# A change to a kernel

A Trainium2 kernel in raw Bass. Each change is traced through the code before it is run; then its result is given, and at the end why.

## The inputs

From the reference program:

~~~python
D_MODEL = 1024
BATCH = 1
SEQ = 256
DEPTH = 2
BLOCK = 128
EPS = 1e-6
ROPE_BASE = 10000.0
MLA_HEADS = 8
MLA_NOPE = 64
MLA_ROPE = 32
MLA_V = 64
MLA_Q_RANK = 384
MLA_KV_RANK = 256
RET_HEADS = 8
RET_DK = 64
RET_DV = 128
SWA_HEADS = 16
SWA_KV_HEADS = 2
SWA_DIM = 64
WINDOW = 128
SB_HEADS = 8
SB_DIM = 64
D_FF = 3584
N_EXPERTS = 8
TOP_K = 2
MOE_BLOCK = 256
AB_SPLITS = (MLA_Q_RANK, MLA_KV_RANK, MLA_ROPE, RET_HEADS * RET_DK, RET_HEADS * RET_DK, RET_HEADS * RET_DV, RET_HEADS * RET_DV)
AB_IN = sum(AB_SPLITS)
AB_MIX = MLA_HEADS * MLA_V + RET_HEADS * RET_DV
CD_SPLITS = (SWA_HEADS * SWA_DIM, SWA_KV_HEADS * SWA_DIM, SWA_KV_HEADS * SWA_DIM, SB_HEADS * SB_DIM, SB_HEADS * SB_DIM, SB_HEADS * SB_DIM)
CD_IN = sum(CD_SPLITS)
CD_MIX = SWA_HEADS * SWA_DIM + SB_HEADS * SB_DIM
kernel_name = "hybrid_mla_retention_swa_stickbreak_moe"
_drawn_inputs = setup_inputs
def setup_inputs(seed: int = 0) -> dict:
    key = jax.random.key(seed)
    ks = iter(jax.random.split(key, 32))
    NE = (DEPTH + 1) // 2
    NO = DEPTH // 2
    def w(shape, fan_in):
        return jax.random.normal(next(ks), shape, jnp.float32) * (fan_in ** -0.5)
    def gain(shape):
        return 1.0 + 0.02 * jax.random.normal(next(ks), shape, jnp.float32)
    return {
        'x': jax.random.normal(next(ks), (BATCH, SEQ, D_MODEL), jnp.float32),
        'ab_norm': gain((NE, D_MODEL)),
        'ab_w_in': w((NE, D_MODEL, AB_IN), D_MODEL),
        'mla_q_norm': gain((NE, MLA_Q_RANK)),
        'mla_w_uq': w((NE, MLA_Q_RANK, MLA_HEADS * (MLA_NOPE + MLA_ROPE)), MLA_Q_RANK),
        'mla_kv_norm': gain((NE, MLA_KV_RANK)),
        'mla_w_ukv': w((NE, MLA_KV_RANK, MLA_HEADS * (MLA_NOPE + MLA_V)), MLA_KV_RANK),
        'ret_gn': gain((NE, RET_HEADS * RET_DV)),
        'ab_w_out': w((NE, AB_MIX, D_MODEL), AB_MIX),
        'ffn_norm': gain((NE, D_MODEL)),
        'ffn_w_gate': w((NE, D_MODEL, D_FF), D_MODEL),
        'ffn_w_up': w((NE, D_MODEL, D_FF), D_MODEL),
        'ffn_w_down': w((NE, D_FF, D_MODEL), D_FF),
        'cd_norm': gain((NO, D_MODEL)),
        'cd_w_in': w((NO, D_MODEL, CD_IN), D_MODEL),
        'swa_sinks': 0.5 * jax.random.normal(next(ks), (NO, SWA_HEADS), jnp.float32),
        'cd_w_out': w((NO, CD_MIX, D_MODEL), CD_MIX),
        'moe_norm': gain((NO, D_MODEL)),
        'moe_router': w((NO, D_MODEL, N_EXPERTS), D_MODEL),
        'moe_w_gate': w((NO, N_EXPERTS, D_MODEL, D_FF), D_MODEL),
        'moe_w_up': w((NO, N_EXPERTS, D_MODEL, D_FF), D_MODEL),
        'moe_w_down': w((NO, N_EXPERTS, D_FF, D_MODEL), D_FF),
        'final_norm': gain((D_MODEL,)),
    }
def setup_inputs(seed=0):
    import zlib
    import numpy as np
    out = dict(_drawn_inputs(seed))
    spreads = {}
    factors = {'mla_q_norm': 8.0,
     'mla_kv_norm': 3.275,
     'ret_gn': 3.955,
     'cd_norm': 3.147,
     'swa_sinks': 26.665,
     'final_norm': 7.989,
     'ffn_norm': 3.0,
     'moe_norm': 4.513}
    for name, (base, spread) in spreads.items():
        noise = np.random.default_rng([zlib.crc32(name.encode()), seed]).standard_normal(out[name].shape)
        drawn = base * np.exp(spread * noise) if base else spread * noise
        out[name] = __import__('jax').numpy.asarray(drawn.astype(out[name].dtype))
    for name, factor in factors.items():
        out[name] = (out[name] * factor).astype(out[name].dtype)
    return out
~~~

## The kernel

This version passes the check below. Parts that the changes do not touch are left out, as marked.

~~~python
from contextlib import ExitStack
import concourse.bass as bass
from concourse import mybir
F32 = mybir.dt.float32
F32R = mybir.dt.float32r
I32 = mybir.dt.int32
ALU = mybir.AluOpType
ACT = mybir.ActivationFunctionType
AX = mybir.AxisListType.X
P = 128
TB = 2
D = 1024
# ... lines 13 to 15 left out
Q_RANK, KV_RANK, ROPE = 384, 256, 32
RET_H, RET_DK, RET_DV = 8, 64, 128
AB_IN = 3744
A_KV, A_KR, A_RQK, A_RV, A_RG = 384, 640, 672, 1696, 2720
# ... lines 20 to 31 left out
IN_CH = 8
UNIT = 1024
NBUF = 4
SLOT = 2048
SLOT_BYTES = SLOT * 4
U_AB_IN = 0
U_AB_OUT = U_AB_IN + 4 * IN_CH
U_FFN = U_AB_OUT + KM
U_CD_IN = U_FFN + 12 * NFC
U_CD_OUT = U_CD_IN + 4 * IN_CH
# ... lines 42 to 58 left out
def trunk(nc, x, consts, decay_t, ab_w_in, w_uq, w_ukv, ab_w_out, f_gate, f_up, f_down,
          cd_w_in, cd_w_out, router, m_gate, m_up, m_down, moe_gain, final_gain, out):
    with ExitStack() as ctx:
# ... lines 62 to 68 left out
        ARENA = CONST_OFF + (CONST_BYTES + 63) // 64 * 64 + 1024
# ... lines 70 to 77 left out
        w_hi = place("w_hi", [P, NBUF, UNIT], F32R, at=SPLIT_AT)
        w_lo = place("w_lo", [P, NBUF, UNIT], F32R, at=SPLIT_AT + 16384)
# ... lines 80 to 88 left out
        rT = place("rT", [P, 8, 256], at=ARENA + 16384)
        proj = place("proj", [P, TB, AB_IN], at=ARENA + 24576)
        mix = place("mix", [P, TB, MIX], at=ARENA + 54528)
        latT = place("latT", [P, 5, 256], at=ARENA + 66816)
        rope_t = place("rope_t", [P, 1024], at=ARENA + 71936)
        gn_t = place("gn_t", [P, 256], at=ARENA + 76032)
        assert ARENA + 77056 <= 229344 - base
        decay = place("decay", [P, RET_H, 256], at=XT_AT)
# ... lines 97 to 113 left out
        mix1 = place("mix1", [P, TB, MIX], at=ARENA + 54528)
        sb_buf = [[place(f"sb_{n}{i}", [P, 384], at=SPLIT_AT + 1536 * (3 * j + i)) for i in range(3)]
                  for j, n in enumerate(("abs", "sp", "t", "a"))]
        xe_hi = place("xe_hi", [P, KD, CAP], F32R, at=XT_AT)
        xe_lo = place("xe_lo", [P, KD, CAP], F32R, at=XT_AT + 8192)
        eh = [place(f"eh{i}", [P, FC], at=ARENA + 2048 * i) for i in range(2)]
        hT_hi = place("hT_hi", [P, 4, CAP], F32R, at=ARENA + 4096)
        hT_lo = place("hT_lo", [P, 4, CAP], F32R, at=ARENA + 6144)
        g_moe_row = place("g_moe_row", [P, D], at=XT_AT + 12288)
        y_hi = place("y_hi", [P, D], F32R, at=ARENA + 8192)
        y_lo = place("y_lo", [P, D], F32R, at=XT_AT + 4096)
        gate_sums = place("gate_sums", [P, 256], at=CONST_OFF + 4 * CONST_AT["cos_m"] // 32 * 32 + 32)
        pick = place("pick", [P, TB, CAP], at=ARENA + 12288)
        pick_g = place("pick_g", [P, TB, CAP], at=ARENA + 13312)
        pickT = place("pickT", [P, TB, P], F32R, at=ARENA + 14336)
        rt = place("rt", [P, 1024], at=ARENA + 15360)
        cnt_i = place("cnt_i", [P, 2], I32, at=ARENA + 19456)
        fgain = place("fgain", [P, D], at=CONST_OFF + 4 * CONST_AT["causal"])
        router_sb = place("router_sb", [P, KD, NE], at=SMALL + 768)
        ss, rms, rstd = small[:, 0:2], small[:, 2:4], small[:, 4:6]
        ss4, rs4, ri4 = small[:, 8:12], small[:, 12:16], small[:, 16:20]
        mx, nm, sm = small[:, 20:52], small[:, 52:84], small[:, 84:116]
        snk, rsm = small[:, 116:148], small[:, 148:180]
        pb = [ctx.enter_context(nc.psum_tensor(f"bank{i}", [P, 512], F32))[:, :] for i in range(8)]
        def sem(name):
            return ctx.enter_context(nc.semaphore(name))
        slot_full = [sem(f"slot_full{s}") for s in range(MOE_SLOTS)]
        hi_ready, split_ready, unit_used = (sem(n) for n in ("hi_ready", "split_ready", "unit_used"))
        dve_step, act_step = sem("dve_step"), sem("act_step")
        tables_in = sem("tables_in")
        consts_in, x_in, decay_in, router_in, gain_in, g_moe_in, rows_scaled, out_done = (
            sem(n) for n in ("consts_in", "x_in", "decay_in", "router_in", "gain_in", "g_moe_in", "rows_scaled",
                             "out_done"))
        sq_done, rms_done, rstd_done, xn_done, xT_banked, xT_hi_done, xT_done, h_done = (
            sem(n) for n in ("sq_done", "rms_done", "rstd_done", "xn_done", "xT_banked", "xT_hi_done",
                             "xT_done", "h_done"))
# ... lines 150 to 158 stand in the diff
            sem(n) for n in ("s_banked", "nm_done", "exp_done", "pT_banked", "pT_done", "pv_done"))
        mla_out = sem("mla_out")
        ret_banked, ret_decayed, ret_out, gn_var, gn_sd, gn_out = (
            sem(n) for n in ("ret_banked", "ret_decayed", "ret_out", "gn_var", "gn_sd", "gn_out"))
        f_silu, f_prod, f_hi_done, f_lo_done = (
            sem(n) for n in ("f_silu", "f_prod", "f_hi_done", "f_lo_done"))
        kdup_done, cT_banked, cT_act, cT_dve, sink_in, sink_exp, swa_out = (
            sem(n) for n in ("kdup_done", "cT_banked", "cT_act", "cT_dve", "sink_in", "sink_exp", "swa_out"))
        z_banked, ln_done, sp_done, acc_banked, t_done, a_done, sb_pv = (
            sem(n) for n in ("z_banked", "ln_done", "sp_done", "acc_banked", "t_done", "a_done",
                             "sb_pv"))
        sb_out = sem("sb_out")
        logits_banked, shifted, exp_logits, sel_done, pos_banked, count_done, moe_done = (
            sem(n) for n in ("logits_banked", "shifted", "exp_logits", "sel_done", "pos_banked", "count_done",
                             "moe_done"))
        pick_done, y_hi_done, pickT_done = (sem(n) for n in ("pick_done", "y_hi_done", "pickT_done"))
        prep_done, gather_banked, gather_hi, gathered, pgt_banked, pgt_done, e_silu, e_prod, h_banked, \
            hT_done, hT_lo_done, y_done, sc_banked, sc_done = (
                sem("e_" + n) for n in ("prep", "gather_banked", "gather_hi", "gathered", "pgt_banked",
                                        "pgt_done", "silu", "prod", "h_banked", "hT", "hT_lo", "y",
                                        "sc_banked", "sc_done"))
        posm = rt[:, 0:16].rearrange("p (e t) -> p e t", t=TB)
        gate = rt[:, 16:32].rearrange("p (e t) -> p e t", t=TB)
        place_gate = rt[:, 440:441]
        class Steps:
            def __init__(self, sem, eng=None):
                self.sem, self.n, self.eng = sem, 0, eng
            def __call__(self, ins):
                self.n += 1
                ins.then_inc(self.sem, 1)
            def settle(self):
                self.eng.wait_ge(self.sem, self.n)
        vs, as_ = Steps(dve_step), Steps(act_step)
        def f32(ap):
            return ap.bitcast(F32)
        def bc(ap, n, at=1):
# ... lines 195 to 197 left out
        def mm3(out_, a_hi, a_lo, b_hi, b_lo, first, last, **kw):
            nc.tensor.matmul(out_, a_hi, b_hi, start=first, stop=False, **kw)
            nc.tensor.matmul(out_, a_hi, b_lo, start=False, stop=False, **kw)
            return nc.tensor.matmul(out_, a_lo, b_hi, start=False, stop=last, **kw)
        def hi_unit(act, src, buf, width, full, unit):
            act.wait_ge(*full)
            act.wait_ge(unit_used, unit + 1)
            nc.scalar.activation(w_hi[:, buf, 0:width], src, ACT.Copy).then_inc(hi_ready, 1)
# ... lines 206 to 209 left out
        class InProj:
            def __init__(self, layer, w, cols, dst, unit0, loads0):
                self.layer, self.cols, self.dst, self.unit0 = layer, cols, dst, unit0
                self.width = cols // IN_CH
# ... lines 214 to 223 left out
            def evac(self, act, i, jj):
                act.wait_ge(unit_used, self.unit0 + 8 * i + 4 * jj + 4 + NBUF)
                for tb in range(TB):
                    ins = nc.scalar.activation(
                        self.dst[:, tb, bass.ds(i * (2 * self.width) + jj * self.width, self.width)],
                        pb[2 * jj + tb][:, 0:self.width], ACT.Copy, scale=rstd[:, tb:tb + 1])
                ins.then_inc(proj_done, 1)
            def act(self, act):
# ... lines 232 to 234 left out
                with act.Fori(0, IN_CH // 2 - 1) as i:
# ... lines 236 to 239 left out
                n = IN_CH // 2 - 1
# ... lines 241 to 248 left out
            def dve(self, dve):
# ... lines 250 to 252 left out
                with dve.Fori(1, IN_CH // 2) as i:
                    for jj in range(2):
                        self.lo(dve, i, jj)
            def pe(self, pe):
                w = self.width
                with pe.Fori(0, IN_CH // 2) as i:
                    for jj in range(2):
                        pe.wait_ge(proj_done, IN_CH * self.layer + 2 * i + jj + 1)
                        for u in range(4):
# ... lines 262 to 271 left out
                            ins.then_inc(unit_used, 1)
# ... lines 273 to 277 left out
            def loads_rest(self, sp):
                with sp.Fori(1, IN_CH // 2) as i:
# ... lines 280 to 283 left out
        ab = InProj(0, ab_w_in, AB_IN, proj, U_AB_IN, 0)
        cd = InProj(1, cd_w_in, CD_IN, proj1, U_CD_IN, 12)
        def sums_of_squares(act, use, by_block):
# ... lines 287 to 292 left out
            nc.scalar.activation(rms, ss, ACT.Sqrt, bias=const("eps", 0, 1), scale=1.0 / D).then_inc(rms_done, 1)
        def inverse_rms(dve, use):
            dve.wait_ge(rms_done, use + 1)
            nc.vector.reciprocal(rstd, rms).then_inc(rstd_done, 1)
        def turned_act(act, use, gain, dst):
            for k in range(KD):
                act.wait_ge(xT_banked, 4 * use + k // 2 + 1)
                nc.scalar.activation(dst[:, k, :], norm_bank(use, k), ACT.Copy,
                                     scale=const(gain, k, k + 1)).then_inc(xT_hi_done, 1)
        def turned_dve(dve, use, gain):
            for k in range(KD):
                dve.wait_ge(xT_hi_done, KD * use + (k // 2) * 2 + 2)
                nc.vector.scalar_tensor_tensor(
                    out=xT_lo[:, k, :], in0=norm_bank(use, k), scalar=const(gain, k, k + 1),
                    in1=f32(xT_hi[:, k, :]), op0=ALU.mult, op1=ALU.subtract).then_inc(xT_done, 1)
# ... lines 308 to 325 left out
        def mix_pe(pe, layer, src):
# ... lines 327 to 339 left out
            unit0 = U_CD_OUT if layer else U_AB_OUT
            for k in range(KM):
                pe.wait_ge(mixT_done, KM * layer + k + 1)
                pe.wait_ge(split_ready, unit0 + k + 1)
                for tb in range(TB):
                    for n in range(2):
                        t = slice(tb * P, tb * P + P)
                        w = slice(n * 512, n * 512 + 512)
                        ins = mm3(pb[2 * tb + n], mixT_hi[:, k, t], mixT_lo[:, k, t],
                                  w_hi[:, k % NBUF, w], w_lo[:, k % NBUF, w], k == 0, k == KM - 1)
                ins.then_inc(unit_used, 1)
# ... lines 351 to 356 left out
        def mix_act(act, layer, gain):
            def out_hi(k):
                s, before = OUT_SLOTS[layer][k // 2], OUT_BEFORE[layer][k // 2]
                hi_unit(act, out_src(layer, k), k % NBUF, UNIT, (slot_full[s], 16 * (before + 1)),
                        (U_CD_OUT if layer else U_AB_OUT) + k)
            out_hi(0)
            out_hi(1)
            for b in range(6):
                act.wait_ge(mixT_banked, 6 * layer + b + 1)
                for k in (2 * b, 2 * b + 1):
                    nc.scalar.activation(mixT_hi[:, k, :], pb[MIX_BANKS[b]][:, (k % 2) * 256:(k % 2) * 256 + 256],
                                         ACT.Copy, scale=const(gain, k, k + 1)).then_inc(mixT_hi_done, 1)
# ... lines 369 to 371 left out
        def mix_dve(dve, layer, gain, before_sums):
            unit0 = U_CD_OUT if layer else U_AB_OUT
            def out_lo(k):
                lo_unit(dve, out_src(layer, k), k % NBUF, UNIT, unit0 + k)
            out_lo(0)
            out_lo(1)
            for b in range(6):
                dve.wait_ge(mixT_hi_done, KM * layer + 2 * b + 2)
                for k in (2 * b, 2 * b + 1):
                    nc.vector.scalar_tensor_tensor(
                        out=mixT_lo[:, k, :], in0=pb[MIX_BANKS[b]][:, (k % 2) * 256:(k % 2) * 256 + 256],
                        scalar=const(gain, k, k + 1), in1=f32(mixT_hi[:, k, :]), op0=ALU.mult,
# ... lines 384 to 388 left out
            dve.wait_ge(unit_used, unit0 + KM + NBUF)
# ... lines 390 to 395 left out
        class Softmax:
            def __init__(self, heads, first, q, k, v, bias, coef, sinks, turn_banks, out_at):
                self.turn_banks = turn_banks
                self.heads, self.first, self.q, self.k, self.v = heads, first, q, k, v
# ... lines 400 to 424 left out
            def pe_step(self, pe, i):
                if i < self.heads:
                    self.scores(pe, i)
                if 1 <= i <= self.heads:
                    self.turn(pe, i - 1)
                if 2 <= i < self.heads + 2:
                    self.values(pe, i - 2)
            def dve_step(self, dve, i):
                if i < self.heads:
                    self.maximum(dve, i)
                if 1 <= i <= self.heads and self.turned_by_dve(i - 1):
                    self.turned_ready(dve, i - 1)
                    nc.vector.tensor_copy(pT_sb[(i - 1) % 2], self.turned_bank(i - 1)).then_inc(pT_done, 1)
            def maximum(self, dve, i):
# ... lines 439 to 442 left out
                vs(nc.vector.scalar_tensor_tensor(out=s_sb[i % 2], in0=self.bias, scalar=self.coef(i),
                                                  in1=pb[i % 2][:, 0:384], op0=ALU.mult, op1=ALU.add))
                vs.settle()
                vs(nc.vector.tensor_reduce(mx[:, 2 * i:2 * i + 1], s_sb[i % 2][:, 0:P], AX, ALU.max))
                vs(nc.vector.tensor_reduce(mx[:, 2 * i + 1:2 * i + 2], s_sb[i % 2][:, P:384], AX, ALU.max))
                vs.settle()
                m = mx[:, 2 * i:2 * i + 2]
                if self.sinks is None:
                    ins = nc.vector.tensor_scalar(nm[:, 2 * i:2 * i + 2], m, -1.0, None, ALU.mult)
                else:
                    ins = nc.vector.tensor_scalar(nm[:, 2 * i:2 * i + 2], m, self.sinks[:, i:i + 1], -1.0,
                                                  ALU.max, ALU.mult)
                ins.then_inc(nm_done, 1)
            def act_step(self, act, i):
                if i < self.heads:
# ... lines 458 to 465 left out
                if 1 <= i <= self.heads and not self.turned_by_dve(i - 1):
                    self.turned_ready(act, i - 1)
                    nc.scalar.activation(pT_sb[(i - 1) % 2], self.turned_bank(i - 1), ACT.Copy).then_inc(pT_done, 1)
            def turned_by_dve(self, i):
                return self is swa and i % 4 in DVE_TURNS
            def turned_bank(self, i):
                return pb[self.turn_banks[i % len(self.turn_banks)]][:, 0:384]
            def turned_ready(self, eng, i):
                n = self.first + i
                eng.wait_ge(pT_banked, n + 1)
                if n >= 2:
                    eng.wait_ge(pv_done, n - 1)
        def quad_at(bank, i):
            return tuple(bank[:, tb * 256 + (i % 4) * 64:tb * 256 + (i % 4) * 64 + 64] for tb in range(TB))
        DVE_TURNS = (0, 2)
        def half_rows(i):
            return slice((i % 2) * 64, (i % 2) * 64 + 64)
        QK_BANKS = (2, 7)
        MLA_BANKS = (7, 3)
        mla = Softmax(MLA_H, 0, lambda i: qT[0:MLA_D, i, :], lambda i: kT[0:MLA_D, i, :],
                      lambda i, t: kvh[:, t, i * 128 + NOPE:i * 128 + 128], const("causal"), lambda i: 1.0, None, (2,),
                      lambda i: quad_at(pb[MLA_BANKS[i // 4]], i))
        swa = Softmax(SWA_H, MLA_H, lambda i: cT[half_rows(i), i // 2, :],
                      lambda i: cT[half_rows(i), 8 + i // 8, :],
                      lambda i, t: proj1[:, t, C_SV + (i // 8) * 64:C_SV + (i // 8) * 64 + 64], const("dist"),
                      lambda i: -2.0 ** (-8.0 * (i + 1) / SWA_H), const("sinks"), (2,),
                      lambda i: quad_at(pb[3 + i // 4 % 2], i))
        def l0_act(act):
            act.wait_ge(proj_done, IN_CH + 2)
            for tb in range(TB):
                as_(nc.scalar.activation(mix[:, tb, 0:Q_RANK], proj[:, tb, 0:Q_RANK], ACT.Square,
                                         accum_out=ss4[:, tb:tb + 1]))
                as_(nc.scalar.activation(mix[:, tb, Q_RANK:A_KR], proj[:, tb, A_KV:A_KR], ACT.Square,
                                         accum_out=ss4[:, 2 + tb:3 + tb]))
            as_.settle()
            nc.scalar.activation(rs4[:, 0:2], ss4[:, 0:2], ACT.Sqrt, bias=const("eps", 0, 1),
                                 scale=1.0 / Q_RANK).then_inc(lat_rms, 1)
            nc.scalar.activation(rs4[:, 2:4], ss4[:, 2:4], ACT.Sqrt, bias=const("eps", 0, 1),
                                 scale=1.0 / KV_RANK).then_inc(lat_rms, 1)
            for tb in range(TB):
# ... lines 506 to 527 stand in the diff
                    kcat[:, tb, :].rearrange("p (h d) -> p h d", d=MLA_D)[:, :, 0:NOPE],
                    kvh[:, tb, :].rearrange("p (h d) -> p h d", d=128)[:, :, 0:NOPE], ACT.Copy)
            ins.then_inc(nope_done, 1)
            for dst, banked, done, scale in ((qT, q_banked, qT_done, MLA_D ** -0.5), (kT, k_banked, kT_done, 1.0)):
                for part in range(2):
                    act.wait_ge(banked, part + 1)
                    for b in range(2):
                        i = 4 * part + 2 * b
                        ins = nc.scalar.activation(dst[0:MLA_D, i:i + 2, :].rearrange("p h t -> p (h t)"),
                                                   pb[QK_BANKS[b]][0:MLA_D, :], ACT.Copy, scale=scale)
                    ins.then_inc(done, 1)
            for i in range(MLA_H + 1):
                mla.act_step(act, i)
                if i == 3:
                    act.wait_ge(gn_var, 1)
                    nc.scalar.activation(gn_t[:, 128:144],
                                         gn_t[:, 96:128].rearrange("p (g s) -> p g s", s=2)[:, :, 1], ACT.Sqrt,
                                         bias=const("eps", 0, 1)).then_inc(gn_sd, 1)
        def rope(x_, cos, sin, half, a, b, out_, heads=None):
            vs(nc.vector.tensor_tensor(a, x_, cos, ALU.mult))
            vs(nc.vector.tensor_tensor(b[:, :, 0:half], x_[:, :, half:2 * half], sin[:, :, 0:half], ALU.mult))
            vs(nc.vector.tensor_tensor(b[:, :, half:2 * half], x_[:, :, 0:half], sin[:, :, half:2 * half],
                                       ALU.mult))
            vs.settle()
            if heads is not None:
# ... lines 553 to 572 stand in the diff
                           bc(const("cos_r", 64 * tb, 64 * tb + 64), 16), bc(const("sin_r", 64 * tb, 64 * tb + 64), 16),
                           32, rqk[:, tb, :].rearrange("p (h d) -> p h d", d=64),
                           rope_t.rearrange("p (h d) -> p h d", d=64),
                           rqk[:, tb, :].rearrange("p (h d) -> p h d", d=64))
                ins.then_inc(rqk_done, 1)
                dve.wait_ge(rqk_done, tb + 1)
            rot_r(0)
            rot_r(1)
            for tb in range(TB):
                ins = rope(proj[:, tb, A_KR:A_RQK].unsqueeze(1), bc(const("cos_m", 32 * tb, 32 * tb + 32), 1),
                           bc(const("sin_m", 32 * tb, 32 * tb + 32), 1), 16, t3[:, 2 * tb:2 * tb + 1, :],
                           t3[:, 2 * tb + 1:2 * tb + 2, :],
                           kcat[:, tb, :].rearrange("p (h d) -> p h d", d=MLA_D)[:, :, NOPE:MLA_D], heads=MLA_H)
                ins.then_inc(kcat_done, 1)
                dve.wait_ge(kcat_done, tb + 1)
            dve.wait_ge(qh_done, 1)
            for tb in range(TB):
                xq = qh[:, tb, :].rearrange("p (h d) -> p h d", d=MLA_D)[:, :, NOPE:MLA_D]
                ins = rope(xq, bc(const("cos_m", 32 * tb, 32 * tb + 32), 8),
# ... lines 592 to 604 stand in the diff
                if i >= 2:
                    dve.wait_ge(ret_out, i - 1)
                nc.vector.tensor_tensor(s_sb[i % 2][:, 0:256], pb[i % 2][:, 0:256], decay[:, i, :],
                                        ALU.mult).then_inc(ret_decayed, 1)
                nc.vector.tensor_tensor(s_sb[i % 2][:, 256:384], pb[i % 2][:, 256:384], decay[:, i, 0:P],
# ... lines 610 to 624 stand in the diff
                    vs(nc.vector.reciprocal(gn_t[:, 144:160], gn_t[:, 128:144]))
                    vs.settle()
                for g in range(g0, g0 + 4):
                    tb, i = groups[g]
                    nc.vector.tensor_scalar(mix[:, tb, 512 + i * P:512 + i * P + P], ret_o(g),
                                            gn_t[:, 96 + 2 * g:97 + 2 * g], gn_t[:, 144 + g:145 + g],
                                            ALU.subtract, ALU.mult).then_inc(gn_out, 1)
            def gated(tb):
                dve.wait_ge(gn_out, RET_H * (tb + 1))
                dve.wait_ge(silu_rg, TB)
                ins = nc.vector.tensor_tensor(mix[:, tb, 512:MIX], mix[:, tb, 512:MIX], proj[:, tb, A_RG:AB_IN],
                                              ALU.mult)
                vs(ins)
            def mla_quad(m):
                dve.wait_ge(pv_done, 4 * m + 4)
                vs(nc.vector.reciprocal(rsm[:, 8 * m:8 * m + 8], sm[:, 8 * m:8 * m + 8]))
                vs.settle()
                r2 = rsm[:, 8 * m:8 * m + 8].rearrange("p (h t) -> p h t", t=TB)
                for tb in range(TB):
                    ins = nc.vector.tensor_tensor(
                        mix[:, tb, 256 * m:256 * m + 256].rearrange("p (h d) -> p h d", d=64),
# ... lines 646 to 666 stand in the diff
            for nh in range(2):
                pe.wait_ge(slot_full[4 + nh], 16)
                for tb in range(TB):
                    for k in range(3):
                        ins = nc.tensor.matmul(pb[3 + 2 * nh + tb][:, 0:384], latT[:, k, tb * P:tb * P + P],
                                               ring[4 + nh][:, k * 384:k * 384 + 384], start=k == 0, stop=k == 2)
            ins.then_inc(qkv_banked, 1)
            pe.wait_ge(slot_full[6], 16)
            for nh in range(2):
                for tb in range(TB):
                    for k in range(2):
                        ins = nc.tensor.matmul(pb[(7, 0, 1, 2)[2 * nh + tb]], latT[:, 3 + k, tb * P:tb * P + P],
                                               ring[6][:, k * 1024 + nh * 512:k * 1024 + nh * 512 + 512],
                                               start=k == 0, stop=k == 1)
            ins.then_inc(qkv_banked, 1)
            pe.wait_ge(qh_done, 1)
            pe.wait_ge(rqk_done, 2)
            for b in range(8):
                for tb in range(TB):
# ... lines 686 to 692 stand in the diff
                for i in range(4 * part, 4 * part + 4):
                    for tb in range(TB):
                        c0 = (i % 2) * 256 + tb * P
                        ins = nc.tensor.transpose(pb[QK_BANKS[i % 4 // 2]][0:MLA_D, c0:c0 + P],
                                                  src[:, tb, i * MLA_D:i * MLA_D + MLA_D], const("ident"))
                ins.then_inc(banked, 1)
            def ret_values(i):
                pe.wait_ge(ret_decayed, 2 * i + 2)
                o0, o1 = (pb[3 + 2 * tb + i // 4][:, (i % 4) * P:(i % 4) * P + P] for tb in range(TB))
                v0, v1 = (proj[:, tb, A_RV + i * P:A_RV + i * P + P] for tb in range(TB))
                a = s_sb[i % 2]
                nc.tensor.matmul(o0, a[:, 0:P], v0, start=True, stop=True)
                nc.tensor.matmul(o1, a[:, P:256], v0, start=True, stop=False)
                nc.tensor.matmul(o1, a[:, 256:384], v1, start=False, stop=True).then_inc(ret_out, 1)
            for i in range(RET_H + 1):
                if i < RET_H:
                    if i >= 2:
                        pe.wait_ge(ret_decayed, 2 * i - 2)
                    r = half_rows(i)
                    nc.tensor.matmul(pb[i % 2][:, 0:256], rT[r, 4 + i // 2, 0:P], rT[r, i // 2, :],
                                     start=True, stop=True)
                    nc.tensor.matmul(pb[i % 2][:, 256:384], rT[r, 4 + i // 2, P:256], rT[r, i // 2, P:256],
                                     start=True, stop=True).then_inc(ret_banked, 1)
                if i >= 1:
                    ret_values(i - 1)
                if i == 1:
                    pe.wait_ge(qrope_done, 2)
                    turn_heads(qh, 0, q_banked)
                if i == 3:
                    pe.wait_ge(qT_done, 1)
                    turn_heads(qh, 1, q_banked)
                if i == 5:
                    pe.wait_ge(qT_done, 2)
                    pe.wait_ge(nope_done, 1)
                    pe.wait_ge(kcat_done, 2)
                    turn_heads(kcat, 0, k_banked)
# ... lines 729 to 738 left out
        def l1_act(act):
            for r in range(0, 9, 2):
                act.wait_ge(cT_banked, r + 1)
                nc.scalar.activation(cT[:, 2 * r:2 * r + 2, :].rearrange("p b t -> p (b t)"), pb[r % 8], ACT.Copy,
                                     scale=0.125 if r in (0, 2, 6) else 1.0).then_inc(cT_act, 1)
            def ln_part(i):
# ... lines 745 to 749 left out
                as_.settle()
                as_(nc.scalar.activation(b, b, ACT.Exp, scale=-1.0))
                as_.settle()
# ... lines 753 to 758 left out
            def quad_out(bank, m, col, done):
                nc.scalar.activation(mix1[:, :, col + 256 * m:col + 256 * m + 256],
                                     bank.rearrange("p (b c) -> p b c", b=TB), ACT.Copy).then_inc(done, 1)
# ... lines 762 to 778 left out
        def l1_dve(dve):
            dve.wait_ge(proj_done, 2 * IN_CH + 2)
# ... lines 781 to 784 left out
            for r in range(1, 9, 2):
# ... lines 786 to 789 left out
                else:
                    ins = nc.vector.tensor_scalar(o, pb[r], 0.125, None, ALU.mult)
                ins.then_inc(cT_dve, 1)
            def softplus(i):
# ... lines 794 to 799 left out
                vs.settle()
                v = sp_.rearrange("p (b q) -> p b q", q=P)[:, 0:3:2, :]
                nc.vector.tensor_tensor(v, v, bc(const("before"), 2), ALU.mult).then_inc(sp_done, 1)
# ... lines 803 to 823 left out
            vs.settle()
            vs(nc.vector.reciprocal(rsm[:, 0:n2], sm[:, 0:n2]))
            dve.wait_ge(swa_out, 4)
            vs.settle()
            r2 = rsm[:, 0:n2].rearrange("p (h t) -> p h t", t=TB)
            for tb in range(TB):
                o = mix1[:, tb, 0:SWA_H * HD].rearrange("p (h d) -> p h d", d=HD)
                ins = nc.vector.tensor_tensor(o, o, bc(r2[:, :, tb], HD, 2), ALU.mult)
            ins.then_inc(mix_done, 1)
        def l1_pe(pe):
            pe.wait_ge(proj_done, 2 * IN_CH + 2)
# ... lines 835 to 915 left out
        def f_gate_up(pe, kind, c, first):
            b0 = 0 if kind == "g" else 2
            for u in range(4):
# ... lines 919 to 928 left out
                ins.then_inc(unit_used, 1)
        G_LAST = U_FFN + 8 + 12 * (NFC - 2)
        def f_down_pe(pe, first, start, stop, fT_hi=fT_hi, fT_lo=fT_lo):
            for t in range(4):
# ... lines 933 to 938 left out
                ins.then_inc(unit_used, 1)
        def f_silu_act(act, c, g_end):
            act.wait_ge(unit_used, g_end + NBUF)
# ... lines 942 to 945 left out
        def f_round(act, c):
            act.wait_ge(f_prod, 2 * c + 2)
            nc.scalar.activation(fT_last_hi if isinstance(c, int) and c == NFC - 1 else fT_hi, fg, ACT.Copy).then_inc(f_hi_done, 1)
        def f_prod_dve(dve, c, u_end):
            dve.wait_ge(unit_used, u_end + NBUF)
            for b in range(2):
                dve.wait_ge(f_silu, 2 * c + b + 1)
                v = fg[:, 2 * b:2 * b + 2, :].rearrange("p j t -> p (j t)")
                nc.vector.tensor_tensor(v, v, pb[2 + b], ALU.mult).then_inc(f_prod, 1)
# ... lines 955 to 975 left out
        def ffn_dve(dve):
# ... lines 977 to 994 left out
            dve.wait_ge(unit_used, U_CD_IN + NBUF)
# ... lines 996 to 1026 left out
        def m_used(kind, c, q):
            return unit_used, UPE * q + (U_MOE + 4 * items.index((kind, c)) + 4 + NBUF)
# ... lines 1029 to 1058 left out
        def m_units(item):
            n0 = 4 * items.index(item)
            return [(n // 2, n % 2, n, n % NBUF) for n in range(n0, n0 + 4)]
# ... lines 1062 to 1067 left out
        def gather_act(act, r, q):
            act.wait_ge(gather_banked, 2 * q + (r + 1))
            nc.scalar.activation(xe_hi[:, 4 * r:4 * r + 4, :].rearrange("p k t -> p (k t)"), pb[2 + r],
                                 ACT.Copy).then_inc(gather_hi, 1)
# ... lines 1072 to 1089 left out
        def prepare_gates(dve, e, part):
            for tb in range(TB):
                nc.vector.tensor_scalar(pick_g[:, tb, :], const("iota", CAP * part, CAP * part + CAP),
                                        posm[:, one(e), tb], gate[:, one(e), tb], ALU.is_equal,
                                        ALU.mult).then_inc(prep_done, 1)
        LAST = NFC - 1
        def moe_act(act, part):
# ... lines 1097 to 1100 left out
            def turned(c, q):
                act.wait_ge(h_banked, 7 * q + (c + 2))
                nc.scalar.activation(hT_hi.rearrange("p j t -> p (j t)"), pb[6], ACT.Copy).then_inc(hT_done, 1)
            def outputs(q):
# ... lines 1105 to 1107 left out
                for n in range(2):
                    nc.scalar.activation(y_hi[:, n * 512:n * 512 + 512], pb[4 + n], ACT.Copy,
                                         scale=place_gate).then_inc(y_hi_done, 1)
            def expert(e, q, last):
                for c in range(1, NFC):
# ... lines 1113 to 1115 left out
                    if c == 1:
                        act.wait_ge(pgt_banked, q + 1)
                        nc.scalar.activation(gate_sums, pb[7][:, 0:256], ACT.Copy,
# ... lines 1119 to 1124 left out
                if last:
# ... lines 1126 to 1144 left out
        def moe_dve(dve, part):
            def product(c, q):
                dve.wait_ge(*m_used("u", c, q))
                dve.wait_ge(e_silu, 7 * q + (c + 1))
                nc.vector.tensor_tensor(eh[c % 2], eh[c % 2], pb[2 * (c % 2) + 1], ALU.mult).then_inc(e_prod, 1)
# ... lines 1150 to 1154 left out
            def outputs_rest(q):
                for n in range(2):
                    w = slice(n * 512, n * 512 + 512)
                    dve.wait_ge(y_hi_done, 2 * q + (n + 1))
                    ins = nc.vector.scalar_tensor_tensor(out=y_lo[:, w], in0=pb[4 + n], scalar=place_gate,
                                                         in1=f32(y_hi[:, w]), op0=ALU.mult, op1=ALU.subtract)
# ... lines 1161 to 1166 left out
            def expert(e, q, last):
                for c in range(1, NFC):
# ... lines 1169 to 1180 left out
                    if c == 1 and not last:
# ... lines 1182 to 1189 left out
                if not last:
# ... lines 1191 to 1194 left out
                if not last:
# ... lines 1196 to 1212 left out
        def moe_pe(pe, part):
            def gate_up(kind, c, q):
                bank = pb[2 * (c % 2) + (kind == "u")]
                for m, u, n, buf in m_units((kind, c)):
# ... lines 1217 to 1222 left out
                    ins.then_inc(unit_used, 1)
# ... lines 1224 to 1231 left out
            def down(c, q):
# ... lines 1233 to 1235 left out
                for m, u, n, buf in m_units(("d", c)):
# ... lines 1237 to 1242 left out
                    ins.then_inc(unit_used, 1)
# ... lines 1244 to 1251 left out
            def expert(q, last):
# ... lines 1253 to 1267 left out
                if last:
# ... lines 1269 to 1317 left out
        def route_dve(dve):
            for k in range(KD):
                dve.wait_ge(xT_banked, 12 + k // 2 + 1)
                nc.vector.tensor_scalar(xT32[:, k, :], norm_bank(3, k), const("g_moe", k, k + 1), None,
                                        ALU.mult).then_inc(xT_hi_done, 1)
# ... lines 1323 to 1325 left out
            for tb in range(TB):
                vs(nc.vector.tensor_scalar(lg[:, tb * NE:tb * NE + NE], pb[tb][:, 0:NE],
                                           rstd[:, tb:tb + 1], None, ALU.mult))
            vs.settle()
# ... lines 1330 to 1336 left out
            vs.settle()
            for tb in range(TB):
                e2 = eq[:, 64 * tb:64 * tb + 64]
                vs(nc.vector.tensor_tensor(e2, e2, const("lower8"), ALU.mult))
                nc.vector.tensor_scalar(shf[:, tb * NE:tb * NE + NE], lg[:, tb * NE:tb * NE + NE],
                                        lmax[:, tb:tb + 1], None, ALU.subtract).then_inc(shifted, 1)
            vs.settle()
            vs(nc.vector.tensor_tensor(gt, gt, eq, ALU.add))
            vs.settle()
            vs(nc.vector.tensor_reduce(rank, gt.rearrange("p (j i) -> p j i", i=NE), AX, ALU.add))
            vs.settle()
            nc.vector.tensor_scalar(sel, rank, 2.0, None, ALU.is_lt).then_inc(sel_done, 1)
            dve.wait_ge(g_moe_in, 16)
            for tb in range(TB):
                nc.vector.scalar_tensor_tensor(out=xn[:, tb, :], in0=h[:, tb, :], scalar=rstd[:, tb:tb + 1],
                                               in1=g_moe_row, op0=ALU.mult, op1=ALU.mult).then_inc(rows_scaled, 1)
            dve.wait_ge(sel_done, 1)
            dve.wait_ge(pos_banked, 1)
            vs(nc.vector.scalar_tensor_tensor(out=pos1, in0=pb[5][:, 0:16], scalar=1.0, in1=sel, op0=ALU.add,
                                              op1=ALU.mult))
            vs(nc.vector.tensor_reduce(cmax, pb[5][:, 16:24], AX, ALU.max))
            vs.settle()
            for tb in range(TB):
                vs(nc.vector.tensor_scalar(posm[:, 0:NE, tb], pos1[:, tb * NE:tb * NE + NE], -1.0, None, ALU.add))
            vs.settle()
# ... lines 1362 to 1364 left out
        def gates(dve):
            dve.wait_ge(exp_logits, 1)
            vs(nc.vector.tensor_tensor(num, ex, sel, ALU.mult))
            vs.settle()
            vs(nc.vector.tensor_reduce(den, num.rearrange("p (t e) -> p t e", e=NE), AX, ALU.add))
            vs.settle()
            vs(nc.vector.reciprocal(rden, den))
            vs.settle()
            for tb in range(TB):
                vs(nc.vector.tensor_scalar(gate[:, 0:NE, tb], num[:, tb * NE:tb * NE + NE], rden[:, tb:tb + 1],
                                           None, ALU.mult))
            vs.settle()
# ... lines 1377 to 1383 left out
        def _(sp):
# ... lines 1385 to 1390 left out
            for nh in range(2):
                sp.dma_start(ring[4 + nh][:, 0:1152].rearrange("p (k n) -> p k n", k=3),
                             w_uq[0].rearrange("(k p) n -> p k n", p=P)[:, :, nh * 384:nh * 384 + 384]).then_inc(
                                 slot_full[4 + nh], 16)
# ... lines 1395 to 1406 left out
            sp.wait_ge(unit_used, U_AB_OUT + NBUF)
            sp.dma_start(decay, decay_t).then_inc(decay_in, 16)
            sp.wait_ge(qkv_banked, 1)
            for i in range(4, 6):
                out_load(ab_w_out, 0, i)
            for kind, i0 in (("g", 0), ("u", 2)):
                for half in range(2):
                    sp.wait_ge(split_ready, U_AB_OUT + 2 * (i0 + half) + 2)
                    f_load(sp, kind, 0, half)
            for kind in "gdu":
                for half in range(2):
                    done = {"g": U_FFN, "d": U_AB_OUT + 8, "u": U_FFN + 4}[kind] + 2 * half + 2
# ... lines 1419 to 1435 left out
            for i, done in enumerate((d6 + 2, d6 + 4, None, U_CD_IN + 26, U_CD_IN + 28, U_CD_IN + 30)):
                if done is None:
                    sp.wait_ge(qkv_banked, 2)
# ... lines 1439 to 1444 left out
            sp.wait_ge(unit_used, U_CD_OUT + NBUF)
# ... lines 1446 to 1449 left out
            for s, last in ((4, 2), (5, 4)):
                sp.wait_ge(split_ready, U_CD_OUT + last)
# ... lines 1452 to 1455 left out
            for s, last in ((6, 6), (0, 8), (1, 10), (2, 12)):
                sp.wait_ge(split_ready, U_CD_OUT + last)
# ... lines 1458 to 1465 left out
        def _(act):
# ... lines 1467 to 1492 left out
            nc.scalar.activation(rms, ss, ACT.Sqrt, bias=const("eps", 0, 1), scale=1.0 / D).then_inc(rms_done, 1)
        @block.tensor
        def _(pe):
            pe.sem_inc(unit_used, NBUF)
# ... lines 1497 to 1513 left out
        def _(dve):
# ... lines 1515 to 1519 left out
            dve.sem_inc(proj_done, 2)
# ... lines 1521 to 1530 left out
            for tb in range(TB):
                nc.vector.tensor_scalar(xn[:, tb, :], h[:, tb, :], rstd[:, tb:tb + 1], None,
                                        ALU.mult).then_inc(xn_done, 1)
# ... lines 1534 to 1545 left out
            nc.vector.reciprocal(rstd, rms).then_inc(rstd_done, 1)
            dve.wait_ge(rstd_done, 5)
            for tb in range(TB):
                nc.vector.scalar_tensor_tensor(out=xn[:, tb, :], in0=h[:, tb, :], scalar=rstd[:, tb:tb + 1],
                                               in1=fgain, op0=ALU.mult, op1=ALU.mult).then_inc(xn_done, 1)
def shape_tables(np):
# ... lines 1552 to 1582 left out
    lg = np.log1p(-(2.0 ** (-5.0 - np.arange(RET_H))))
# ... lines 1584 to 1616 left out
~~~

## The check

Each version is built for the chip and then run in the instruction-level simulator with its race detector on. The run must end, and the outputs must be finite and agree with the reference within bounds. A version can fail by a data race, a semaphore race, a deadlock, NaN or inf, wrong values, a read of memory that it has not written, or a refusal by the build. The simulator fills memory that was never written with NaN and refuses most reads of bytes that still belong to an earlier tile.

## Change 1, to the kernel above

~~~diff
--- before.py
+++ after.py
@@ -150,9 +150,9 @@
         proj_done = sem("proj_done")
         mix_done, mixT_banked, mixT_hi_done, mixT_done, outp_banked = (
             sem(n) for n in ("mix_done", "mixT_banked", "mixT_hi_done", "mixT_done", "outp_banked"))
-        lat_rms, lat_scaled, lat_banked, latT_done, qkv_banked, qh_done, kvh_done, nope_done, qrope_done, \
+        lat_rms, lat_inverse, lat_banked, latT_done, qkv_banked, qh_done, kvh_done, nope_done, qrope_done, \
             kcat_done, rqk_done, q_banked, k_banked, r_banked, qT_done, kT_done, rT_done, silu_rg = (
-                sem(n) for n in ("lat_rms", "lat_scaled", "lat_banked", "latT_done", "qkv_banked", "qh_done",
+                sem(n) for n in ("lat_rms", "lat_inverse", "lat_banked", "latT_done", "qkv_banked", "qh_done",
                                  "kvh_done", "nope_done", "qrope_done", "kcat_done", "rqk_done", "q_banked",
                                  "k_banked", "r_banked", "qT_done", "kT_done", "rT_done", "silu_rg"))
         s_banked, nm_done, exp_done, pT_banked, pT_done, pv_done = (
@@ -506,22 +506,20 @@
                 nc.scalar.activation(proj[:, tb, A_RG:AB_IN], proj[:, tb, A_RG:AB_IN],
                                      ACT.Silu).then_inc(silu_rg, 1)
             act.wait_ge(qkv_banked, 1)
+            act.wait_ge(lat_inverse, 1)
             for nh in range(2):
                 for tb in range(TB):
                     ins = nc.scalar.activation(qh[:, tb, nh * 384:nh * 384 + 384],
-                                               pb[3 + 2 * nh + tb][:, 0:384], ACT.Copy)
+                                               pb[3 + 2 * nh + tb][:, 0:384], ACT.Copy,
+                                               scale=ri4[:, tb:tb + 1])
             ins.then_inc(qh_done, 1)
             act.wait_ge(qkv_banked, 2)
             for nh in range(2):
                 for tb in range(TB):
                     ins = nc.scalar.activation(kvh[:, tb, nh * 512:nh * 512 + 512],
-                                               pb[(7, 0, 1, 2)[2 * nh + tb]], ACT.Copy)
+                                               pb[(7, 0, 1, 2)[2 * nh + tb]], ACT.Copy,
+                                               scale=ri4[:, 2 + tb:3 + tb])
             ins.then_inc(kvh_done, 1)
-            act.wait_ge(r_banked, 1)
-            for b in range(4):
-                ins = nc.scalar.activation(rT[:, 2 * b:2 * b + 2, :].rearrange("p h t -> p (h t)"),
-                                           pb[3 + b], ACT.Copy)
-            ins.then_inc(rT_done, 1)
             act.wait_ge(kvh_done, 1)
             for tb in range(TB):
                 ins = nc.scalar.activation(
@@ -553,20 +551,14 @@
                 a, b = (t[:, 0, :].unsqueeze(1).to_broadcast([P, heads, 2 * half]) for t in (a, b))
             return nc.vector.tensor_tensor(out_, a, b, ALU.add)
         def l0_dve(dve):
-            dve.wait_ge(lat_rms, 2)
-            vs(nc.vector.reciprocal(ri4, rs4))
-            vs.settle()
-            for tb in range(TB):
-                nc.vector.tensor_scalar(proj[:, tb, 0:Q_RANK], proj[:, tb, 0:Q_RANK], ri4[:, tb:tb + 1], None,
-                                        ALU.mult).then_inc(lat_scaled, 1)
-                nc.vector.tensor_scalar(proj[:, tb, A_KV:A_KR], proj[:, tb, A_KV:A_KR], ri4[:, 2 + tb:3 + tb],
-                                        None, ALU.mult).then_inc(lat_scaled, 1)
-            dve.wait_ge(unit_used, U_AB_OUT + NBUF)
             dve.wait_ge(lat_banked, 1)
             for b in range(5):
-                ins = nc.vector.tensor_scalar(latT[:, b, :], pb[b // 2][:, (b % 2) * 256:(b % 2) * 256 + 256],
+                ins = nc.vector.tensor_scalar(latT[:, b, :], pb[4 + b // 2][:, (b % 2) * 256:(b % 2) * 256 + 256],
                                               const("g_lat", b, b + 1), None, ALU.mult)
             ins.then_inc(latT_done, 1)
+            dve.wait_ge(lat_rms, 2)
+            nc.vector.reciprocal(ri4, rs4).then_inc(lat_inverse, 1)
+            dve.wait_ge(unit_used, U_AB_OUT + NBUF)
             t3 = rope_t.rearrange("p (a n) -> p a n", n=32)
             def rot_r(tb):
                 ins = rope(proj[:, tb, A_RQK:A_RV].rearrange("p (h d) -> p h d", d=64),
@@ -592,13 +584,25 @@
                            bc(const("sin_m", 32 * tb, 32 * tb + 32), 8), 16, t3[:, 0:8, :], t3[:, 8:16, :], xq)
                 ins.then_inc(qrope_done, 1)
                 dve.wait_ge(qrope_done, tb + 1)
+            for b in range(4):
+                dve.wait_ge(r_banked, b + 1)
+                ins = nc.vector.tensor_copy(rT[:, 2 * b:2 * b + 2, :].rearrange("p h t -> p (h t)"), pb[3 + b])
+            ins.then_inc(rT_done, 1)
             groups = [(tb, i) for tb in range(TB) for i in range(RET_H)]
             def ret_o(g):
                 tb, i = groups[g]
                 return pb[3 + 2 * tb + i // 4][:, (i % 4) * P:(i % 4) * P + P]
-            def statistics(i0):
-                for g in [*range(i0, i0 + 4), *range(RET_H + i0, RET_H + i0 + 4)]:
+            def statistics(heads):
+                for g in [tb * RET_H + i for tb in range(TB) for i in heads]:
                     vs(nc.vector.bn_stats(gn_t[:, 6 * g:6 * g + 6], ret_o(g)))
+            def variances(heads, last):
+                vs.settle()
+                for g in [tb * RET_H + i for tb in range(TB) for i in heads]:
+                    ins = nc.vector.bn_aggr(gn_t[:, 96 + 2 * g:98 + 2 * g], gn_t[:, 6 * g:6 * g + 6])
+                    if not last or g < len(groups) - 1:
+                        vs(ins)
+                if last:
+                    ins.then_inc(gn_var, 1)
             dve.wait_ge(decay_in, 16)
             for i in range(RET_H):
                 dve.wait_ge(ret_banked, i + 1)
@@ -610,15 +614,10 @@
                                         ALU.mult).then_inc(ret_decayed, 1)
                 if i == RET_H - 2:
                     dve.wait_ge(ret_out, 4)
-                    statistics(0)
+                    statistics(range(4))
+                if i == RET_H - 1:
+                    variances(range(4), False)
             dve.wait_ge(ret_out, RET_H)
-            def variances():
-                vs.settle()
-                for g in range(len(groups)):
-                    ins = nc.vector.bn_aggr(gn_t[:, 96 + 2 * g:98 + 2 * g], gn_t[:, 6 * g:6 * g + 6])
-                    if g < len(groups) - 1:
-                        vs(ins)
-                ins.then_inc(gn_var, 1)
             def normalised(g0):
                 if g0 == 0:
                     dve.wait_ge(gn_sd, 1)
@@ -646,21 +645,22 @@
                         pb[MLA_BANKS[m]][:, 256 * tb:256 * tb + 256].rearrange("p (h d) -> p h d", d=64),
                         bc(r2[:, :, tb], 64, 2), ALU.mult)
                 ins.then_inc(mix_done if m else mla_out, 1)
-            between = {0: [lambda: statistics(4)], 1: [variances],
-                       4: [lambda: normalised(0)], 5: [lambda: normalised(4)],
-                       6: [lambda: normalised(8), lambda: gated(0)],
-                       7: [lambda: normalised(12), lambda: mla_quad(0), lambda: gated(1)]}
+            between = {0: [lambda: statistics(range(4, 6))], 1: [lambda: statistics(range(6, 8))],
+                       2: [lambda: variances(range(4, 8), True)],
+                       4: [lambda: normalised(0), lambda: normalised(4)], 5: [lambda: gated(0)],
+                       6: [lambda: normalised(8), lambda: normalised(12)],
+                       7: [lambda: gated(1), lambda: mla_quad(0)]}
             for i in range(MLA_H):
                 mla.dve_step(dve, i)
                 for part in between.get(i, []):
                     part()
             mla_quad(1)
         def l0_pe(pe):
-            pe.wait_ge(lat_scaled, 4)
+            pe.wait_ge(proj_done, 4)
             for b in range(5):
                 c0 = b * P
                 for tb in range(TB):
-                    ins = nc.tensor.transpose(pb[b // 2][:, (b % 2) * 256 + tb * P:(b % 2) * 256 + tb * P + P],
+                    ins = nc.tensor.transpose(pb[4 + b // 2][:, (b % 2) * 256 + tb * P:(b % 2) * 256 + tb * P + P],
                                               proj[:, tb, c0:c0 + P], const("ident"))
             ins.then_inc(lat_banked, 1)
             pe.wait_ge(latT_done, 1)
@@ -686,7 +686,8 @@
                     c0 = (b % 2) * 256 + tb * P
                     ins = nc.tensor.transpose(pb[3 + b // 2][:, c0:c0 + P], rqk[:, tb, b * P:b * P + P],
                                               const("ident"))
-            ins.then_inc(r_banked, 1)
+                if b % 2:
+                    ins.then_inc(r_banked, 1)
             pe.wait_ge(rT_done, 1)
             pe.wait_ge(kvh_done, 1)
             def turn_heads(src, part, banked):
~~~

### Trace

1. Hunks in diff order.
 - Semaphores: `lat_scaled` becomes `lat_inverse`.
 - `l0_act`: waits `lat_inverse`; the `qh` and `kvh` evacuations gain `scale=ri4[...]`; the `rT` copies leave ACT.
 - `l0_dve` head: scaling of `proj` is removed; `latT` is read from banks 4 to 6; the `lat_rms` wait and reciprocal move after `latT`.
 - `l0_dve` middle: four `rT` copies from banks 3 to 6 on `r_banked` 1 to 4; `statistics` and `variances` take head ranges.
 - `between`: new schedule.
 - `l0_pe`: `wait_ge(lat_scaled, 4)` becomes `wait_ge(proj_done, 4)`; transposes go to `pb[4 + b // 2]`; `r_banked` increments once per odd b.

2. Latent algebra. RMS scaling is one factor per token. `qh` and `kvh` have tokens on partitions, so `ri4[:, tb:tb+1]` for q and `ri4[:, 2+tb:3+tb]` for kv match the `ss4` layout (0,1 for q; 2,3 for kv). The gain `g_lat` is still applied per rank row. A [P,1] scale operand on ACTIVATE is legal and already used in `evac`. Values agree.

3. `lat_inverse`. The reciprocal writes `ri4` and increments it; ACT waits 1 before the first `qh` copy, and the `kvh` copies follow on the same queue. ACT raises `lat_rms` twice before reaching that wait, and DVE needs `lat_banked` from PE first, which needs nothing from ACT past the projection. No cycle here.

4. What does `proj_done` 4 guarantee? `dve.sem_inc(proj_done, 2)` seeds 2. Each `evac` adds 1, in order (0,0), (0,1), ..., (3,1), so layer 0 ends at 10, matching `wait_ge(proj_done, IN_CH + 2)` in `l0_act`. Width is 3744/8 = 468. Value 4 means columns 0 to 935 are written. The transposes read columns 0 to 639 (b = 0..4, c0 = 0..512). The data is there.

5. Which evacuations has PE itself passed? `InProj.pe` waits `2*i + jj + 1`; its last trip, i=3, jj=1, waits 8, so six evacuations are done, through (2,1). Thus the new wait for 4 adds nothing, and evacuations (3,0) and (3,1) may still be running. They read `pb[2 * jj + tb]`: (3,0) reads banks 0 and 1, (3,1) reads banks 2 and 3.

6. Do the transposes collide with those? They write banks 4, 5 and 6, which are disjoint from 0 to 3. The move of banks closes this part. Earlier users of 4 to 6 through `norm_bank` are in left-out lines; `turned_dve` reads them before `xT_done`.

7. What does PE write next? After `pe.wait_ge(latT_done, 1)` and `pe.wait_ge(slot_full[4 + nh], 16)`, the first matmul goes to `pb[3 + 2 * nh + tb]` with nh=0, tb=0: bank 3. Evacuation (3,1), tb=1, reads bank 3 on ACT. Is there a chain from that read to this write?
 - `latT_done` comes from DVE, which now waits only `lat_banked`, which comes from PE's own transposes. No ACT work lies in that chain.
 - `slot_full[4]` comes from an SP load of `w_uq`; no printed line links it to the evacuation. SP's earlier lines are left out.
 - The count 10 is awaited only in `l0_act`. Its consequence `lat_rms` is awaited by DVE after `latT_done` has been given.
 - DVE's `wait_ge(unit_used, U_AB_OUT + NBUF)` also now stands after `latT_done`, and it counts PE's work, not ACT's.

8. The removed block carried that order: ACT waited 10, gave `lat_rms`, DVE scaled and gave `lat_scaled`, PE waited 4 of those. Before the change every PE write after the projection was behind all eight evacuations. Now a path exists in which PE finishes its last projection unit, transposes, gets `latT_done`, and issues the matmul into bank 3 while ACT has not finished `pb[3][:, 0:468]`. The matmul, with its start flag, overwrites projection sums ACT has yet to read. The Trainium skill's PSUM page also names a TensorE write with a ScalarE access in the same bank and quadrant a collision.

9. The second group repeats it. `pb[(7, 0, 1, 2)[...]]` writes banks 0, 1 and 2 after only `slot_full[6]`, with (3,0) and (3,1) reading 0, 1 and 2. There is no wait on `qh_done` between. In time, ten transposes and five DVE operations separate the accesses, so ACT usually finishes first; that is duration, not order, and a detector working from semaphores sees none.

10. `rT` on DVE. PE writes bank 3 with b=0,1 and increments; DVE waits 1, 2, 3, 4 and copies banks 3, 4, 5, 6. PE waited `qh_done`, so the `qh` reads of those banks are over. PE then waits `rT_done`. DVE reaches the copies after both rope passes, which need `qh_done` only. That `rT_done` rides on the last copy is sound, since VectorE's queue is strict FIFO.

11. Statistics. At i=6 heads 0 to 3 (g 0–3, 8–11) go behind `ret_out` 4; at i=7 `variances(range(4), False)` settles and aggregates eight groups, all counted by `vs`. Then heads 4–5, 6–7, then `variances(range(4, 8), True)`, where g=15 alone skips `vs` and gives `gn_var`. ACT waits that after its step 3; DVE gives it after step 2. `normalised(0)` at step 4 waits `gn_sd`, given by ACT after step 3. No deadlock.

12. `between`. `gated(0)` at 5 waits `gn_out` 8, given by `normalised(0)` and `(4)` at 4. `gated(1)` at 7 waits 16, given at 6. `normalised(0)`, which frees bank 3 for `MLA_BANKS`, stays at step 4. Whether values there wait on `gn_out` is in left-out lines; DVE reads it no later than before.

13. Weighing. Algebra, new semaphore counts and the DVE schedule hold. The one fault is the lost order between the last two projection evacuations on ACT (banks 0 to 3) and PE's `w_uq` and `w_ukv` matmuls; bank 3 is met first. No printed line closes it. The forecast is a data race in PSUM, with a small chance that an unseen SP wait orders it.

Verdict before the run: it fails with a data race (chance of passing: 13 in 100).

### Result

The version failed with a data race.

~~~text
PsumBankConflict: PSUM bank conflict (core 0): PE WRITE(bank3) and the earlier Activation READ(bank3) both use PSUM bank 3, partitions 0-31, and nothing orders them: the earlier instruction is Activation instruction #59 and engine PE is only synchronized with Activation instructions through #55.
Prior Instruction I-1247 : ACT Activation out=[dt.float32@proj_75_set+7020:[[7488, 128], [1, 468]]] in=[dt.float32@bank3_set:[[512, 128], [1, 468]], 0, dt.float32@small_71_set+5:[[256, 128], [1, 1]], 0] func=ActivationFunctionType.Copy  update:S[proj_done]++1
Current Instruction I-3918 :  PE Matmult wait:S[slot_full4]>=16 out=[dt.float32@bank3_set:[[512, 128], [1, 384]]] in=[dt.float32@ring4_60_set:[[2048, 128], [1, 384]], dt.float32@latT_77_set:[[1280, 128], [1, 128]]] start_tensor_calc=True stop_tensor_calc=False tile_size=(128, 128) tile_position=(0, 0) 
~~~

## Trying a fix

Steps 7 to 9 already found this fault. Activation instruction #59, I-1247, is the evacuation that reads `bank3_set`; I-3918 is PE's first matmul after `slot_full4`. PE is synchronized only through #55. One wait for `proj_done` at `IN_CH + 2`, before that matmul, also covers banks 0 to 2.

~~~diff
--- before.py
+++ after.py
@@ -665,4 +665,5 @@
             ins.then_inc(lat_banked, 1)
             pe.wait_ge(latT_done, 1)
+            pe.wait_ge(proj_done, IN_CH + 2)
             for nh in range(2):
                 pe.wait_ge(slot_full[4 + nh], 16)
~~~

The seed of 2 and eight evacuations make 10, so all reads of banks 0 to 3 stand before both matmul groups, while the early transposes into banks 4 to 6 are kept. ACT reaches 10 needing only finished projection units, so no cycle appears, and layer 1 raises the count only later. The remaining risk is a second fault hidden in the moved `latT` write or the new DVE schedule, where left-out lines decide. Chance of passing: 84 in 100.

The patched version passed the check.

The pass confirms that `proj_done` 10 before the `w_uq` matmuls ends the reported conflict and that no further fault shows; the patched version was not run on a chip. It cures the fault and keeps the early transposes, giving up only an overlap of those matmuls with the last two evacuations. The same wait covers banks 0 to 2, which no run tested alone. The new DVE schedule passed as part of the whole.

## Why change 1 failed

A TensorE write to a PSUM bank has to stand behind the earlier ScalarE read of that bank in the same quadrant, through a semaphore chain. The rule comes from the check; the Trainium skill's PSUM page adds that the two engines on one bank and quadrant at once raise `PSUM_COLLISION` and can corrupt reads. Before the change, ACT's wait for 10, `lat_rms` and `lat_scaled` carried that order to PE. A chip is exposed if ACT lags so far that its read of bank 3 has not finished when PE's matmul writes there.

The trace in hindsight. The verdict before the run was right, with the right cause. Steps 5, 7 and 8 decided it.

Step 10 is false in "both rope passes, which need `qh_done` only". Three kinds of pass run there, on `rqk`, the key columns and `qh`, in six calls; only the last kind stands behind `dve.wait_ge(qh_done, 1)`, and DVE has by then also waited for `lat_rms` 2 and `unit_used`. Step 7's "awaited only in `l0_act`" is too wide: `InProj.pe` of layer 1 also waits for 10, at i=0, jj=1, but that comes long after the `w_uq` matmuls and changes nothing here.

Steps 6, 7 and 12 touched left-out lines (`norm_bank`, SP's earlier lines, the waits on `gn_out`). The failing run settles step 7's doubt: no SP wait orders the pair. The second place, in step 9, on banks 0 to 2, has no chain in the printed lines either; the message does not name it, and the patched version orders it by the same wait.

To carry over. When a change replaces a wait with an earlier count of a producer's semaphore, list every PSUM bank and SBUF range that later instructions behind the wait read or write, and recount which accesses of other engines the old wait also covered. Moving the first writes to other banks protects only those writes.
